# A change to a kernel

A Trainium2 kernel in raw Bass. Each change is traced through the code before it is run; then its result is given, and at the end why.

## The inputs

From the reference program:

~~~python
D_MODEL = 1024
BATCH = 1
SEQ = 512
DEPTH = 1
D_MIX = 2 * D_MODEL
D_CONV = D_MIX // 2
D_LRU = D_MIX - D_CONV
CONV_GROUPS = 8
LRU_HEADS = 8
LRU_HEAD_DIM = D_LRU // LRU_HEADS
CONV_KERNEL = 31
SHORT_CONV = 4
LRU_C = 8.0
D_IN = 3 * D_CONV + 2 * D_LRU
EPS = 1e-6
N_META = 16
GRID_W = 64
Q_BLOCK = 128
ROPE_THETA = 10000.0
MLA_HEADS = 4
Q_LORA = 256
KV_LORA = 128
NOPE_DIM = 128
ROPE_DIM = 64
V_DIM = 128
QK_DIM = NOPE_DIM + ROPE_DIM
GQA_HEADS = 4
GQA_KV_HEADS = 2
GQA_DIM = 128
AXIAL_HALF = GQA_DIM // 2
MLA_WIDTH = MLA_HEADS * V_DIM
GQA_WIDTH = GQA_HEADS * GQA_DIM
MIX_WIDTH = MLA_WIDTH + GQA_WIDTH
IN_SPLITS = (Q_LORA, KV_LORA, ROPE_DIM, GQA_HEADS * GQA_DIM, GQA_KV_HEADS * GQA_DIM, GQA_KV_HEADS * GQA_DIM)
IN_COLS = sum(IN_SPLITS)
IN_OFFSETS = tuple(int(o) for o in np.cumsum(IN_SPLITS)[:-1])
N_EXPERTS = 32
TOP_K = 4
D_FF = D_MODEL
SWIGLU_LIMIT = 7.0
SWIGLU_ALPHA = 1.702
RMS_EPS = 1e-6
LN_EPS = 1e-5
DEEPNORM_ALPHA = (2.0 * DEPTH) ** 0.25
def setup_inputs(seed=0):
    out = dict(first_inputs(seed))
    for name, value in second_inputs(seed + 1).items():
        if name != "x":
            out[name + "_2"] = value
    return out
def setup_inputs(seed=0):
    import zlib
    import numpy as np
    out = dict(_drawn_inputs(seed))
    spreads = {}
    factors = {'dw_b': 4.444,
     'cln_b': 6.888,
     'pw2_b': 3.803,
     'br': 8.0,
     'bi': 4.67,
     'g_q_a_2': 4.67,
     'g_q_gqa_2': 5.606,
     'g_k_gqa_2': 5.089,
     'b_router_2': 3.538,
     'b_gate_up_2': 8.0,
     'b_down_2': 6.41,
     'ln2_b_2': 2.853}
    for name, (base, spread) in spreads.items():
        noise = np.random.default_rng([zlib.crc32(name.encode()), seed]).standard_normal(out[name].shape)
        drawn = base * np.exp(spread * noise) if base else spread * noise
        out[name] = __import__('jax').numpy.asarray(drawn.astype(out[name].dtype))
    for name, factor in factors.items():
        out[name] = (out[name] * factor).astype(out[name].dtype)
    return out
~~~

## The kernel

This version passes the check below. Parts that the changes do not touch are left out, as marked.

~~~python
from contextlib import ExitStack
import math
import concourse.bass as bass
from concourse import mybir
F32 = mybir.dt.float32
F32R = mybir.dt.float32r
I32 = mybir.dt.int32
U32 = mybir.dt.uint32
ALU = mybir.AluOpType
ACT = mybir.ActivationFunctionType
AX = mybir.AxisListType
P = 128
# ... lines 13 to 24 left out
E = 32
TOPK = 4
# ... lines 27 to 30 left out
NONE = 4096.0
# ... lines 32 to 90 left out
def program(nc, a, out, h1_dram, y_dram):
    slot_rows = nc.dram_tensor("slot_rows", (P * BLOCKS, 2), F32, kind="Internal").ap()
    slot_blocks = slot_rows.rearrange("(p b) w -> p b w", b=BLOCKS)
    with ExitStack() as ctx:
        sems = {}
        def sig(name):
            if name not in sems:
                sems[name] = ctx.enter_context(nc.semaphore(name))
            return sems[name]
        def sb(name, shape, dt=F32):
            return ctx.enter_context(nc.sbuf_tensor(name, shape, dt))
        ps = ctx.enter_context(nc.psum_tensor("ps", [P, 8, 512], F32))
# ... lines 103 to 117 left out
        with nc.sbuf_tensor("arena_head", [P, R_FROM], F32):
            with nc.sbuf_tensor("arena_r", [P, R_TO - R_FROM], F32R) as arena_r:
# ... lines 120 to 251 left out
        gT = m3.take(T, of=arena_r)
# ... lines 253 to 267 left out
        gates = m3.take(TC, TOPK)
        dcur = m3.take(TC, 2)
        cum3 = m3.take(E)
        oh1 = gsig[:, 0, :].rearrange("p (t n) -> p t n", t=TC)
# ... lines 272 to 302 left out
        idx_first = sb("idx_first", [P, 2], I32)
        slot_first = sb("slot_first", [P, 2])
        idx_g, idx_s, gate_s = slots[:, 0:1].bitcast(I32), slots[:, 2:3].bitcast(I32), slots[:, 3:4]
        pair_rows = slots[:, 4:36].rearrange("p (j w) -> p j w", w=2)
# ... lines 307 to 507 left out
        def _(pool):
# ... lines 509 to 533 left out
            pool.wait_ge(sig("slots_made"), 2)
# ... lines 535 to 589 left out
            def store_pairs(lo, hi):
                for j in range(lo, hi):
                    nc.gpsimd.indirect_dma_start(out=slot_rows, out_offset=bass.IndirectOffsetOnAxis(row_at[:, j:j + 1], 0), in_=pair_rows[:, j, :],
                                                 in_offset=None, bounds_check=last_slot, oob_is_err=True).then_inc(sig("slots_stored"), 16)
            pool.wait_ge(sig("idx0_ready"), 1)
            gather(idx_first[:, 0:1])
            pool.wait_ge(sig("oh_ready"), 1)
# ... lines 597 to 611 left out
            pool.wait_ge(sig("slots_made"), 3)
            store_pairs(0, 2)
            pool.wait_ge(sig("idx0_ready"), 4)
            pool.wait_ge(sig("xt_ps"), 2)
            gather(idx_first[:, 1:2])
            store_pairs(2, 8)
            pool.wait_ge(sig("y_ready"), 1)
            pool.wait_ge(sig("idx0_ready"), 3)
# ... lines 620 to 655 left out
        def _(pe):
# ... lines 657 to 690 left out
                    for x_, w_ in ((0, 0), (0, 1), (1, 0)):
                        for dst, kk in keys:
                            i = mm(dst, mine[0][x_], mine[1][w_][:, kk], start=((x_, w_) == (0, 0)), stop=(hh >= HM and x_ == 1))
                    if hh < HM:
                        first, part = qpT[qt][-1] if hh >= qpT[qt][-1][0] else qpT[qt][0]
                        j = hh - first
                        for kr in (krT, krT_lo):
                            for dst, kk in keys:
                                i = mm(dst, part[:, j // 2, j % 2, :], kr[:, kk], start=False, stop=(kr is krT_lo))
                    i.then_inc(sig("scores_ps"), 1)
                def turn(u):
                    if u >= 1:
                        pe.wait_ge(sig("probT"), 2 * u)
                    pe.wait_ge(sig("prob"), u + 1)
                    for c in range(TC):
                        i = nc.tensor.transpose(ps[:, 4, c * P:(c + 1) * P], pr[:, u % 2, c * P:(c + 1) * P], IDENT)
                    i = nc.tensor.transpose(ps[0:META, 5, 0:P], pr[:, u % 2, T:L], IDENT)
                    i.then_inc(sig("probT_ps"), 1)
                def weigh(u):
                    hh, qt = UNITS[u]
                    pe.wait_ge(sig("probT"), 2 * (u + 1))
                    if u >= 2:
                        pe.wait_ge(sig("o_taken"), u - 1)
                    for c in range(LC):
                        r = rows_of(c)
                        if hh < HM:
                            val = vm[0:r, c, hh * P:(hh + 1) * P]
                        else:
                            val = zC[0:r, c, 256 + (hh - HM) // 2 * P:256 + ((hh - HM) // 2 + 1) * P]
                        i = mm(ps[:, 6 + u % 2, 0:P], pT[0:r, u % 2, c * P:(c + 1) * P], val, start=(c == 0), stop=(c == LC - 1))
                    i.then_inc(sig("o_ps"), 1)
                pe.wait_ge(sig("qk_lo"), LO_END)
                scores(0)
                scores(1)
                for u in range(len(UNITS)):
                    turn(u)
                    if u >= 1:
                        weigh(u - 1)
                    if u >= len(UNITS) - 2:
                        turn_o(u - len(UNITS) + 2)
                    if u + 2 < len(UNITS):
                        scores(u + 2)
                weigh(len(UNITS) - 1)
            def turn_o(t):
                pe.wait_ge(sig("o_norm"), 2 * (t + 1))
                for k in range(KD):
                    i = nc.tensor.transpose(ps[:, TURN_BANK[t] + k // 4, (k % 4) * P:(k % 4 + 1) * P], o_tok[:, t, k * P:(k + 1) * P], IDENT)
                i.then_inc(sig("oT_ps"), 1)
            def item_index(one, bank):
                for c in range(TC):
                    i = mm(ps[:, bank, 0:2], one[:, c, :], dcur[:, c, :], start=(c == 0), stop=(c == TC - 1))
                i.then_inc(sig("idx_ps"), 1)
            def turn(x, bank):
                for k in range(4):
                    i = nc.tensor.transpose(ps[:, bank, k * P:(k + 1) * P], x[:, k * P:(k + 1) * P], IDENT)
                return i
            def experts(pe):
                def running(lo, hi, lhs, cols, start, stop):
                    return mm(ps[:, 3 if lo < TC else 2, lo % TC * E:(lo % TC + hi - lo) * E], cst(lhs), cols, start=start, stop=stop)
                every = routed.rearrange("p t e -> p (t e)")
                pe.wait_ge(sig("masks"), TC)
                running(0, 3, "before", every[:, 0:3 * E], True, False)
                running(1, 3, "ones", every[:, 0:2 * E], False, False)
                running(2, 3, "ones", every[:, 0:E], False, True)
                running(3, 4, "ones", cum3, True, False)
                pe.wait_ge(sig("masks"), TC + 1)
                running(3, 4, "before", routed[:, 3, :], False, True).then_inc(sig("lists_ps"), 1)
                running(4, 5, "ones", cum3, True, False)
                running(4, 5, "ones", routed[:, 3, :], False, True).then_inc(sig("lists_ps"), 1)
                pe.wait_ge(sig("masks"), TC + 2)
                pe.wait_ge(sig("pads_zero"), 6)
                for c in range(TC):
                    i = nc.tensor.transpose(ps[:, 5, c * P:(c + 1) * P], gm4[:, c, :], IDENT)
                    if c < 2:
                        i.then_inc(sig(("hi_used", "lo_used")[c]), (SPLITS, SPLITS // 2)[c])
# ... lines 766 to 774 stand in the diff
                pe.wait_ge(sig("over_ready"), 2)
# ... lines 776 to 781 stand in the diff
                n_items = pe.value_load(nint[0:1, 0:1], min_val=E, max_val=E + 16)
                with pe.Fori(0, n_items) as i:
                    def product(c, banks, lhs, k, x_, w_, start, stop):
                        w = split[:, w_, c % SPLITS, :]
                        for q in range(2):
                            m = mm(ps[:, banks + q, :], lhs[:, x_, k, :], w[:, q * 512:(q + 1) * 512], start=start, stop=stop)
                        return m
                    def pair(p, banks, lhs, k, start, stop):
                        for n_ in range(2):
                            c = 2 * p + n_
                            pe.wait_ge(sig("hi_ready"), i * CHUNKS + (c + 1))
                            product(c, banks, lhs, k + n_, 0, 0, start and n_ == 0, False)
                            if p == 10 and n_ == 0:
                                pe.wait_ge(sig("at_lo"), i * 2 + 4)
                            product(c, banks, lhs, k + n_, 1, 0, False, False).then_inc(sig("hi_used"), 1)
                            if p == 9 and n_ == 0:
                                turns_within()
                        pe.wait_ge(sig("lo_ready"), i * PAIRS + (LEAD + p + 1))
                        product(2 * p, banks, lhs, k, 0, 1, False, False)
                        product(2 * p + 1, banks, lhs, k + 1, 0, 1, False, stop).then_inc(sig("lo_used"), 1)
                    def turns_within():
                        pe.wait_ge(sig("act_ready"), i * 2 + 2)
                        turn(actv[:, 512:1024], 6).then_inc(sig("at_ps"), 1)
                        pe.wait_ge(sig("gathered"), i * 16 + 32)
                        turn(xe[:, 0:512], 7).then_inc(sig("xt_ps"), 1)
                        turn(xe[:, 512:1024], 1).then_inc(sig("xt_ps"), 1)
                    pe.wait_ge(sig("xt_lo"), i * 2 + 2)
                    for half in range(2):
# ... lines 810 to 815 stand in the diff
                                    pe.wait_ge(sig("eo_ready"), i + 1)
                                for q in range(2):
                                    mm(ps[:, 2 * half + q, :], eo[:], bgu[:, half * D + q * 512:half * D + (q + 1) * 512], start=False, stop=False)
                            if half == 1 and p == 2:
                                pe.wait_ge(sig("act_ready"), i * 2 + 1)
                                turn(actv[:, 0:512], 6).then_inc(sig("at_ps"), 1)
                            pair(4 * half + p, 2 * half, xTs, 2 * p, p == 0, p == 3)
                    pe.wait_ge(sig("y_ready"), i + 1)
                    for p in range(4):
                        if p == 0:
                            pe.wait_ge(sig("at_lo"), i * 2 + 3)
                        if p == 2:
                            pe.wait_ge(sig("at_hi"), i * 2 + 2)
                        pair(8 + p, 4, aTs, 2 * p, p == 0, p == 3)
                def shares(t):
                    for q in range(2):
                        mm(ps[:, SUM_BANK[t] + q, :], gT[:, t * P:(t + 1) * P], bdown[:, q * 512:(q + 1) * 512], start=True, stop=False)
                def rows_so_far(t, lo, hi):
                    pe.wait_ge(sig(f"side{t}_in"), 16 * (2 * N_MOD // 4 + 1))
                    for q in range(lo, hi):
                        mm(ps[:, SUM_BANK[t] + q, :], IDENT, ybuf[t][:, q * 512:(q + 1) * 512], start=False, stop=False)
                def last_item(t, part):
                    for q in range(2):
                        i = mm(ps[:, SUM_BANK[t] + q, :], oh_last[:, t, :], y_last[part][:, q * 512:(q + 1) * 512], start=False, stop=(part == 1))
                    return i
                shares(0)
                rows_so_far(0, 0, 2)
                wait_alone(pe, sig("y_ready"), n_items + 1)
                pe.wait_ge(sig("oh_ready"), 3)
                last_item(0, 0)
                wait_alone(pe, sig("xt_lo"), n_items * 2 + 2)
                shares(1)
                rows_so_far(1, 0, 1)
                wait_alone(pe, sig("y_ready"), n_items + 2)
                last_item(0, 1).then_inc(sig("sum_ps"), 1)
                rows_so_far(1, 1, 2)
                for t in range(1, TC):
                    if t > 1:
                        shares(t)
                        rows_so_far(t, 0, 2)
                    last_item(t, 0)
                    last_item(t, 1).then_inc(sig("sum_ps"), 1)
            pe.wait_ge(sig("crep"), 1)
            for kk in range(KD):
                pe.wait_ge(sig("xsq"), kk + 1)
                mm(ps[:, 4, :], crep[:, 0, :], rep[:, kk % 2, :], start=(kk == 0), stop=(kk == KD - 1)).then_inc(sig("xsq_summed"), 1)
            pe.wait_ge(sig("const_in"), 16)
            def mod_columns(g):
                for m in range(KD):
                    if m % 2 == 0:
                        pe.wait_ge(sig("mod_used"), MOD_DONE[4 * g + 3] - 3 + m // 2)
                    i = mm(ps[:, 5 + g, m:m + 1], mod_acc[:, g * D + m * P:g * D + (m + 1) * P], ONE, start=True, stop=True)
                i.then_inc(sig("mod_cols"), 1)
            def first_products(part):
                w = first_tile.rearrange("p (k n) -> p k n", k=KD)
                for half in range(2):
                    for k in range(4 * part, 4 * part + 4):
                        if half == 0:
                            pe.wait_ge(sig("hT"), k + 1)
                        i = mm(ps[:, half, :], w[:, k, half * P:(half + 1) * P], hT[:, k, :], start=(k == 0), stop=(k == KD - 1))
                    if part == 1:
                        i.then_inc(sig("u_ready"), 1)
            mod_columns(0)
            pe.wait_ge(first_ready, 16)
            first_products(0)
            mod_columns(1)
            first_products(1)
            def split_tile(s):
                pe.wait_ge(sig("w_hi"), split_count(s))
                pe.wait_ge(sig("w_lo"), split_count(s))
                return split_parts(s)
            THREE = ((0, 0), (1, 0), (0, 1))
            def gate_rows(n):
                if n == 0:
                    pe.wait_ge(sig("crep"), KD + 1)
                wait_tile(pe, T_GATE + n)
# ... lines 892 to 1159 left out
        def _(act):
# ... lines 1161 to 1416 left out
                    act.wait_ge(sig("o_ps"), u - 1)
                A(pT[:, u % 2, 0:T], ps[:, 4, :], ACT.Copy).then_inc(sig("probT"), 1)
                A(pT[0:META, u % 2, T:LC * P], ps[0:META, 5, 0:P], ACT.Copy).then_inc(sig("probT"), 1)
            def mix_high(i):
                n, kk = i // 4, i % 4
                if kk == 0:
                    wait_tile(act, T_O + n)
                    mix_free(act, n)
                    if n == 3:
                        act.wait_ge(sig("w_lo"), N_SPLIT + 4)
                dst = mix_parts(n)[0]
                A(dst[:, kk * 512:(kk + 1) * 512], tile(T_O + n)[:, kk * 512:(kk + 1) * 512], ACT.Copy,
                  scale=ch("g_o", 4 * (n // 2) + kk)).then_inc(sig("w_hi"), 1)
            def o_scale(t):
                for g in range(2):
                    act.wait_ge(sig("o_taken"), 8 * t + 4 * g + 4)
                    st.link(A(o_junk, o_tok[:, t, g * 512:(g + 1) * 512].rearrange("p (a b) -> p a b", a=2), ACT.Square, accum_out=o_ss[:, 2 * t + g:2 * t + g + 1]))
                c_ = slice(2 * t, 2 * t + 2)
                st.link(A(o_ln[:, c_], o_ss[:, c_], ACT.Ln, scale=1.0 / 512, bias=cst("eps6")))
                A(o_rstd[:, c_], o_ln[:, c_], ACT.Exp, scale=-0.5).then_inc(sig("o_rstd"), 1)
            def oT_high(t):
                act.wait_ge(sig("oT_ps"), t + 1)
                for q in range(2):
                    A(oT[t][:, 0, 4 * q:4 * q + 4, :], ps[:, TURN_BANK[t] + q, :].rearrange("p (k n) -> p k n", k=4), ACT.Copy).then_inc(sig("oT"), 1)
            def h1_rstd(t):
                act.wait_ge(sig("ln_var"), t + 1)
                st.link(A(ln_ln[:, t:t + 1], bn_mv[:, t, 1:2], ACT.Ln, bias=cst("eps5")))
                A(ln_rstd[:, t:t + 1], ln_ln[:, t:t + 1], ACT.Exp, scale=-0.5).then_inc(sig("ln_rstd"), 1)
            def h1_out(t):
                act.wait_ge(sig("h1T_ps"), t + 1)
                for q in range(2):
                    A(h1T[:, t % 2, 4 * q:4 * q + 4, :], ps[:, OUT_BANK[t] + q, :].rearrange("p (k n) -> p k n", k=4), ACT.Copy).then_inc(sig("h1T"), 1)
            probs(0)
            for u in range(len(UNITS)):
                if u + 1 < len(UNITS):
                    probs(u + 1)
                turned(u)
                if 2 <= u < 10:
                    mix_high(u - 2)
                if u % 8 == 1 and u >= 9:
                    o_scale(u // 8 - 1)
                if u >= len(UNITS) - 2:
                    oT_high(u - len(UNITS) + 2)
            o_scale(TC - 1)
            oT_high(2)
            for i in range(8, 12):
                mix_high(i)
            oT_high(3)
            for i in range(12, 16):
                mix_high(i)
            act.wait_ge(sig("bgu_in"), 32)
            act.wait_ge(sig("pads_zero"), 5)
            A(bgu[:], bgu_raw, ACT.Copy).then_inc(sig("bgu_hi"), 1)
            act.wait_ge(sig("bias_in"), 48)
            A(bdown, bdown_raw, ACT.Copy).then_inc(sig("bgu_hi"), 1)
            h1_rstd(0)
            h1_rstd(1)
            h1_out(0)
            h1_rstd(2)
            h1_out(1)
            h1_out(2)
            h1_rstd(3)
            def gate_exp(t):
                act.wait_ge(sig("best"), t + 1)
                A(gates[:, t, :], v8[:, t, 0:TOPK], ACT.Exp, bias=nv0[:, t:t + 1], accum_out=gsum[:, t:t + 1]).then_inc(sig("gate_exp"), 1)
            for t in range(TC - 1):
                gate_exp(t)
            h1_out(3)
            gate_exp(TC - 1)
            act.wait_ge(sig("gate_exp"), TC)
            A(unused, ONE, ACT.Sigmoid)
            act.wait_ge(sig("turned_gates"), 1)
            A(gT, ps[:, 5, :], ACT.Copy).then_inc(sig("gT"), 1)
            def high(x, q, bank, signal):
                A(x[:, 0, 4 * q:4 * q + 4, :], ps[:, bank, :].rearrange("p (k n) -> p k n", k=4), ACT.Copy).then_inc(signal, 1)
            for q in range(2):
# ... lines 1493 to 1498 stand in the diff
                act.wait_ge(sig("slot_s_in"), n * 16 + 16)
                A(ysb, ps[:, 4:6, :].rearrange("p a b -> p (a b)"), ACT.Copy, scale=gate_s[:]).then_inc(sig("y_ready"), 1)
            with act.Fori(0, n_items) as i:
                def split_high(lo, hi):
                    for c in range(lo, hi):
                        if c % 2 == 0:
                            j = c // 2
                            act.wait_ge(tile_ready[j % SLOTS], i * 32 + 16 * (loads_before[j % SLOTS] + j // SLOTS + 1))
                        act.wait_ge(sig("hi_used"), i * CHUNKS + (c + 1))
                        if c % 2 == 0:
                            act.wait_ge(sig("lo_ready"), i * PAIRS + (c // 2 + 1))
                        A(split[:, 0, c % SPLITS, :], chunk(c), ACT.Copy).then_inc(sig("hi_ready"), 1)
                def sigmoid(half):
                    act.wait_ge(sig("lo_used"), i * PAIRS + (4 * (half + 1) + SPLITS // 2))
                    gu = ps[:, 2 * half:2 * half + 2, :].rearrange("p b (n o) -> p (b n) o", o=2)
                    A(glu[:, half, :], gu[:, :, 0], ACT.Relu, scale=-1.0, bias=top).then_inc(sig("glu_ready"), 1)
                    act.wait_ge(sig("glu_ready"), i * 2 + (half + 1))
                    A(gsig[:, half, :], glu[:, half, :], ACT.Sigmoid, scale=-SWALPHA, bias=sig_top).then_inc(sig("gsig_ready"), 1)
                split_high(0, 4)
                output(i)
                split_high(4, 12)
                sigmoid(0)
                split_high(12, 16)
                act.wait_ge(sig("at_ps"), i * 2 + 1)
                high(aTs, 0, 6, sig("at_hi"))
                split_high(16, 19)
                sigmoid(1)
                split_high(19, 22)
                act.wait_ge(sig("at_ps"), i * 2 + 2)
                high(aTs, 1, 6, sig("at_hi"))
                for q in range(2):
                    act.wait_ge(sig("xt_ps"), i * 2 + 3 + q)
                    high(xTs, q, 7 - 6 * q, sig("xt_hi"))
                split_high(22, 24)
            act.wait_ge(sig("lo_used"), n_items * PAIRS + SPLITS // 2)
            act.wait_ge(sig("slot_s_in"), n_items * 16 + 16)
            A(y_last[0], ps[:, 4:6, :].rearrange("p a b -> p (a b)"), ACT.Copy, scale=gate_s[:]).then_inc(sig("y_ready"), 1)
            nc.scalar.preload_act_table_set("natural_log_exp_and_others")
            def last_rstd(t):
                act.wait_ge(sig("ln_var"), TC + t + 1)
                st.link(A(ln_ln[:, t:t + 1], bn_mv[:, t, 1:2], ACT.Ln, bias=eps5y))
                A(ln_rstd[:, t:t + 1], ln_ln[:, t:t + 1], ACT.Exp, scale=-0.5).then_inc(sig("ln_rstd"), 1)
            for t in range(TC - 1):
                last_rstd(t)
                act.wait_ge(sig("ln2_vec"), t + 1)
                act.wait_ge(sig("ln_rstd"), TC + t + 1)
                A(ybuf[t], ybuf[t], ACT.Copy, scale=ln_rstd[:, t:t + 1]).then_inc(sig("ln2_normed"), 1)
            last_rstd(TC - 1)
        @block.vector
        def _(dve):
            V = nc.vector
            st = Steps(dve, sig("dve_step"))
            dve.wait_ge(sig("c_sig"), 1)
            V.tensor_tensor(c_act, ch("c", 0, 8), c_sig, ALU.mult).then_inc(sig("vectors"), 1)
            st.link(V.tensor_scalar(lam_neg, ch("lam", 0, 8), -1.0, None, ALU.mult))
            V.tensor_tensor(lam_abs, ch("lam", 0, 8), lam_neg, ALU.max).then_inc(sig("vectors"), 1)
            dve.wait_ge(sig("vectors"), 1)
            def mod_sum(i):
                g, c0 = i // 4, i // 4 * D
                dve.wait_ge(sig(f"side{i % 4}_in"), 32 * (i // 4 + 1))
                if i > 0:
                    dve.wait_ge(sig("mod_used"), MOD_DONE[i - 1])
                for kk in range(2):
                    k = 2 * (i % 4) + kk
                    src = mod_tile(i)[:, kk * D:(kk + 1) * D]
                    if k == 0:
                        st.link(V.tensor_scalar(mod_acc[:, c0:c0 + D], src, c_act[:, k:k + 1], None, ALU.mult))
                    elif k < KD - 1:
                        j = V.scalar_tensor_tensor(mod_acc[:, c0:c0 + D], src, c_act[:, k:k + 1], mod_acc[:, c0:c0 + D], ALU.mult, ALU.add)
                        if kk == 1:
                            j.then_inc(sig("mod_used"), 1)
                        else:
                            st.link(j)
                    else:
                        for q in range(4):
# ... lines 1574 to 1585 left out
            def rest_of(lo, hi):
                for k in range(lo, hi):
                    dve.wait_ge(sig("hT_hi"), k + 1)
                    V.tensor_tensor(hT_low[k], hT[:, k, :], hT_hi[k], ALU.subtract).then_inc(sig("hT_low"), 1)
# ... lines 1590 to 1643 left out
            def weights_low(s):
# ... lines 1645 to 1648 left out
                V.tensor_tensor(lo[:, c_], tile(ring_tile(s))[:, c_], hi[:, c_], ALU.subtract).then_inc(sig("w_lo"), 1)
            def lru_vec(j):
                r, ig, s, al = (lru[:, q, :] for q in range(4))
                dve.wait_ge(sig("logs"), j + 1)
                V.tensor_tensor(r, r, s, ALU.subtract).then_inc(sig("logd"), 1)
# ... lines 1654 to 1667 left out
            V.tensor_scalar(fill_i[:, :, 0], cst("tok", TC - 1, TC).to_broadcast([P, BLOCKS]), float(P), None,
                            ALU.add).then_inc(sig("slots_made"), 1)
            V.memset(fill[:, :, 1], 0.0).then_inc(sig("slots_made"), 1)
            for n in range(N_IN):
# ... lines 1672 to 1702 left out
                else:
# ... lines 1704 to 1710 left out
                    if n == 19:
                        dve.wait_ge(sig("mod_cols"), 3)
                        for k in range(KD):
                            V.tensor_tensor(vc[:, k, :], vc[:, k, :], ps[:, 4, :], ALU.subtract).then_inc(sig("v_pass"), 1)
# ... lines 1715 to 1722 left out
                        for k in range(KD):
                            dve.wait_ge(sig("v_act"), 2 * KD + k + 1)
                            V.tensor_tensor(vc_lo[k], vc[:, k, :], vc_hi[k], ALU.subtract).then_inc(sig("v_pass"), 1)
# ... lines 1726 to 1732 left out
            for k in range(4, KD):
                dve.wait_ge(sig("parts_hi"), k - 3)
                V.tensor_tensor(ylru_lo[k], ylru[:, k, :], ylru_hi[k], ALU.subtract).then_inc(sig("parts"), 1)
# ... lines 1736 to 1740 left out
            for n in range(N_PW2):
# ... lines 1742 to 1744 left out
                for m in (2 * n, 2 * n + 1):
                    dve.wait_ge(sig("parts_hi"), 4 + m + 1)
                    V.tensor_tensor(scs_lo[m], scs[:, m, :], scs_hi[m], ALU.subtract).then_inc(sig("parts"), 1)
                weights_low(n + 2)
            for k in range(4):
                dve.wait_ge(sig("parts_hi"), 4 + KD + k + 1)
                V.tensor_tensor(ylru_lo[k], ylru[:, k, :], ylru_hi[k], ALU.subtract).then_inc(sig("parts"), 1)
# ... lines 1752 to 1792 left out
            def norm_apply(i):
                t = ORDER[i]
                r = rows_of(t)
                for q in range(2):
                    c_ = slice(q * 512, (q + 1) * 512)
                    src = h_half[:, t, :] if q == 0 and t < TC else h[0:r, t, c_]
                    st.go(V.scalar_tensor_tensor(h[0:r, t, c_], src, bn_mv[0:r, t, 0:1], rows1[0:r, 1, c_], ALU.subtract, ALU.mult))
# ... lines 1800 to 1802 left out
            def h_low(i):
                t = ORDER[i]
                for q in range(2):
                    dve.wait_ge(sig("hT2"), max(2 * i + q + 1, 2))
                    V.tensor_tensor(hz[t][:, 1, 4 * q:4 * q + 4, :], turned_h(i, q), hz[t][:, 0, 4 * q:4 * q + 4, :], ALU.subtract).then_inc(sig("hT_lo"), 1)
# ... lines 1808 to 1845 left out
            def rotate(dst1, dst2, x1, x2_, cos, sin, t1, t2, signal=None):
                st.go(V.tensor_tensor(t1, x1, cos, ALU.mult))
                st.link(V.tensor_tensor(t2, x2_, sin, ALU.mult))
                st.link(V.tensor_tensor(dst1, t1, t2, ALU.subtract))
# ... lines 1850 to 1898 left out
            def lo_of(low_, ps_, high_):
                V.tensor_tensor(low_, ps_, high_, ALU.subtract).then_inc(sig("qk_lo"), 1)
# ... lines 1901 to 1909 left out
            def kg_low(t):
                r = rows_of(t)
                dve.wait_ge(sig("turned"), AT_C + t + 1)
                for g in range(2):
                    i = V.tensor_tensor(kgT_lo[g][:, t * P:t * P + r], ps[:, 2 + t % 2, g * P:g * P + r], kgT[:, g, t * P:t * P + r], ALU.subtract)
# ... lines 1915 to 1921 left out
            def qp_low(t):
                dve.wait_ge(sig("qkn"), QP_DONE[t])
                for first, part in qpT[t]:
                    lower = part[ROPE:P]
                    i = V.tensor_tensor(lower, rope_ps(t, first, part)[ROPE:P], lower, ALU.subtract)
                i.then_inc(sig("qk_lo"), 1)
            def rotate_qp(t):
# ... lines 1929 to 1940 left out
                st.link(V.tensor_tensor(dv[:, :, :, 0, :], both(t1), both(t2), ALU.subtract))
# ... lines 1942 to 2007 left out
            def mix_low(i):
# ... lines 2009 to 2014 left out
                V.scalar_tensor_tensor(lo[:, c_], tile(T_O + n)[:, c_], ch("g_o", 4 * (n // 2) + kk), hi[:, c_], ALU.mult, ALU.subtract).then_inc(sig("w_lo"), 1)
# ... lines 2016 to 2021 left out
            def oT_low(t):
                for q in range(2):
                    dve.wait_ge(sig("oT"), 2 * t + q + 1)
                    V.tensor_tensor(oT[t][:, 1, 4 * q:4 * q + 4, :], ps[:, TURN_BANK[t] + q, :].rearrange("p (k n) -> p k n", k=4),
                                    oT[t][:, 0, 4 * q:4 * q + 4, :], ALU.subtract).then_inc(sig("oT_lo"), 1)
# ... lines 2027 to 2046 left out
            V.tensor_tensor(bgu[E:2 * E, :], bgu_raw[E:2 * E, :], bgu[E:2 * E, :], ALU.subtract).then_inc(sig("bgu_lo"), 1)
            V.tensor_tensor(bdown[2 * E:3 * E, :], bdown_raw[2 * E:3 * E, :], bdown[2 * E:3 * E, :], ALU.subtract).then_inc(sig("bgu_lo"), 1)
            def h1_norm(t):
                dve.wait_ge(sig("o_used"), (2, 3, 4, 6)[t])
                for half in range(2):
                    c_ = slice(half * 512, (half + 1) * 512)
                    st.go(V.scalar_tensor_tensor(h1[:, t, c_], h[:, t, c_], ALPHA, ps[:, OUT_BANK[t] + half, :], ALU.mult, ALU.add))
                st.wait()
                for q in range(2):
                    st.go(V.bn_stats(bn_part[:, t, 6 * q:6 * q + 6], h1[:, t, q * 512:(q + 1) * 512]))
                st.wait()
                V.bn_aggr(bn_mv[:, t, :], bn_part[:, t, :]).then_inc(sig("ln_var"), 1)
                if t == 0:
                    dve.wait_ge(sig("ln_rows_in"), 32)
                dve.wait_ge(sig("ln_var"), t + 1)
                st.link(V.scalar_tensor_tensor(h1[:, t, :], h1[:, t, :], bn_mv[:, t, 0:1], ln_rows[:, 0, :], ALU.subtract, ALU.mult))
                dve.wait_ge(sig("ln_rstd"), t + 1)
                V.scalar_tensor_tensor(h1[:, t, :], h1[:, t, :], ln_rstd[:, t:t + 1], ln_rows[:, 1, :], ALU.mult, ALU.add).then_inc(sig("h1_ready"), 1)
            def spread(x, n):
                return x.rearrange("p (m o) -> p m o", o=1).to_broadcast([P, x.shape[1], n])
            def over_k(x, n):
                return x.rearrange("p (t k) e -> p t e k", t=n)
            def choose(t):
                k_ = slice(TOPK * t, TOPK * (t + 1))
                dve.wait_ge(sig("logits_ps"), t + 1)
                st.link(V.tensor_tensor(logit[:, t, :], ps[:, OUT_BANK[t], 0:E], qk_rows[:, 2 * P:2 * P + E], ALU.add))
                st.link(V.max(v8[:, t, :], logit[:, t, :]))
                V.tensor_scalar(nv0[:, t:t + 1], v8[:, t, 0:1], -1.0, None, ALU.mult).then_inc(sig("best"), 1)
                st.link(V.max_index(i8[:, t, :], v8[:, t, :], logit[:, t, :]))
                st.link(V.tensor_copy(if4[:, k_], i8[:, t, 0:TOPK]))
                st.link(V.tensor_tensor(mk[:, k_, :], cst("iota", 0, E).rearrange("p (o e) -> p o e", o=1).to_broadcast([P, TOPK, E]),
                                        spread(if4[:, k_], E), ALU.is_equal))
                V.tensor_reduce(routed[:, t:t + 1, :], over_k(mk[:, k_, :], 1), AX.X, ALU.add).then_inc(sig("masks"), 1)
            def gates_of(lo, hi):
                n, k_ = hi - lo, slice(TOPK * lo, TOPK * hi)
                dve.wait_ge(sig("gate_exp"), hi)
                st.link(V.reciprocal(gsum[:, lo:hi], gsum[:, lo:hi]))
                st.link(V.scalar_tensor_tensor(gates[:, lo:hi, :], gates[:, lo:hi, :], 1.0 / ALPHA, spread(gsum[:, lo:hi], TOPK), ALU.mult, ALU.mult))
                st.link(V.tensor_tensor(mkt[:, k_, :], mk[:, k_, :], spread(gates[:, lo:hi, :].rearrange("p t k -> p (t k)"), E), ALU.mult))
                st.link(V.tensor_reduce(gmat[:, lo:hi, :], over_k(mkt[:, k_, :], n), AX.X, ALU.add))
                return V.tensor_copy(gm4[:, lo:hi, E:3 * E].rearrange("p t (o e) -> p t o e", o=2),
                                     gmat[:, lo:hi, :].rearrange("p t (o e) -> p t o e", o=1).to_broadcast([P, n, 2, E]))
            def one_hot(dst, expert):
                V.tensor_tensor(dst, cst("iota").rearrange("p (o e) -> p o e", o=1).to_broadcast([P, TC, P]),
                                posm[:, :, expert:expert + 1].to_broadcast([P, TC, P]), ALU.is_equal).then_inc(sig("oh_ready"), 1)
            def low(x, q, bank, signal):
                V.tensor_tensor(x[:, 1, 4 * q:4 * q + 4, :], ps[:, bank, :].rearrange("p (k n) -> p k n", k=4),
                                x[:, 0, 4 * q:4 * q + 4, :], ALU.subtract).then_inc(signal, 1)
            for t in range(TC - 1):
                h1_norm(t)
            dve.wait_ge(sig("o_used"), 5)
            choose(0)
            h1_norm(TC - 1)
            for t in range(1, TC - 1):
                choose(t)
            dve.wait_ge(sig("masks"), TC - 1)
            st.link(V.tensor_tensor(cum3, routed[:, 0, :], routed[:, 1, :], ALU.add))
            V.tensor_tensor(cum3, cum3, routed[:, 2, :], ALU.add).then_inc(sig("masks"), 1)
            st.go(gates_of(0, TC - 1))
            st.go(V.tensor_scalar(dcur[:, :, 0], cst("tok"), -NONE, None, ALU.add))
            st.go(V.tensor_scalar(spare, cst("tok", TC - 1, TC), float(P), None, ALU.add))
            st.go(V.tensor_copy(pair_rows_i[:, :, 0].rearrange("p (t k) -> p t k", t=TC), spread(cst("tok"), TOPK)))
            st.go(V.memset(top, LIMIT))
            st.go(V.memset(eps5y, EPS_LN2 / ALPHA ** 2))
            st.link(V.tensor_scalar(over_b, cst("over_t"), 1.0 / P, NONE / P, ALU.mult, ALU.add))
            st.go(V.scalar_tensor_tensor(over_b, cst("over_e"), 4.0, over_b, ALU.mult, ALU.add))
            st.go(V.memset(sig_top, SWALPHA * LIMIT))
            st.go(V.tensor_copy(eint[0:1, 0:E], cst("iota", 0, E)[0:1, :]))
            st.go(V.tensor_scalar(bint[0:1, 0:E], cst("iota", 0, E)[0:1, :], 4.0, None, ALU.mult))
            V.memset(glu[:, 0, 0:1], 0.0).then_inc(sig("lin_ready"), 2)
            V.memset(glu[:, 1, 0:1], 0.0).then_inc(sig("at_lo"), 2)
            both_rows(V.tensor_tensor, 0)
            V.memset(mark[:, 1:2], 0.0).then_inc(sig("lo_ready"), LEAD)
            st.wait()
            choose(TC - 1)
            gates_of(TC - 1, TC).then_inc(sig("masks"), 1)
            dve.wait_ge(sig("masks"), TC + 2)
            st.go(V.tensor_copy(dcur[:, :, 1], gm4[:, :, 0]))
            dve.wait_ge(sig("lists_ps"), 1)
# ... lines 2126 to 2132 stand in the diff
            dve.wait_ge(sig("idx_ps"), 1)
# ... lines 2134 to 2148 stand in the diff
            st.link(V.tensor_tensor(ftmp, feq, over_b, ALU.mult))
# ... lines 2150 to 2158 stand in the diff
            dve.wait_ge(sig("lin_ready"), 2)
            dve.wait_ge(sig("at_lo"), 2)
            dve.wait_ge(sig("list_ready"), 1)
            n_items = dve.value_load(nint[0:1, 0:1], min_val=E, max_val=E + 16)
            with dve.Fori(0, n_items) as i:
                def split_low(p):
                    s_ = slice(2 * p % SPLITS, 2 * p % SPLITS + 2)
                    dve.wait_ge(sig("hi_ready"), i * CHUNKS + (2 * p + 2))
                    dve.wait_ge(sig("lo_used"), i * PAIRS + (p + 1))
                    V.tensor_tensor(split[:, 1, s_, :].rearrange("p a b -> p (a b)"), chunk_pair(p),
                                    split[:, 0, s_, :].rearrange("p a b -> p (a b)"), ALU.subtract).then_inc(sig("lo_ready"), 1)
                def clip_linear(half):
                    dve.wait_ge(sig("glu_ready"), i * 2 + (half + 1))
                    gu = ps[:, 2 * half:2 * half + 2, :].rearrange("p b (n o) -> p (b n) o", o=2)
                    V.tensor_scalar(actv[:, half * 512:(half + 1) * 512], gu[:, :, 1], LIMIT, -LIMIT, ALU.min, ALU.max)
                def gate_part(half):
                    gu = ps[:, 2 * half:2 * half + 2, :].rearrange("p b (n o) -> p (b n) o", o=2)
                    dve.wait_ge(sig("gsig_ready"), i * 2 + (half + 1))
                    V.scalar_tensor_tensor(gsig[:, half, :], gu[:, :, 0], LIMIT, gsig[:, half, :], ALU.min, ALU.mult).then_inc(sig("lin_ready"), 1)
                def activation(half):
                    a_ = actv[:, half * 512:(half + 1) * 512]
                    dve.wait_ge(sig("lin_ready"), i * 2 + (half + 3))
                    V.scalar_tensor_tensor(a_, a_, 1.0, gsig[:, half, :], ALU.add, ALU.mult).then_inc(sig("act_ready"), 1)
                for p in range(4):
                    split_low(p)
                split_low(4)
                split_low(5)
                clip_linear(0)
                gate_part(0)
                activation(0)
                split_low(6)
                split_low(7)
                dve.wait_ge(sig("at_hi"), i * 2 + 1)
                low(aTs, 0, 6, sig("at_lo"))
                split_low(8)
                clip_linear(1)
                gate_part(1)
                activation(1)
                split_low(9)
                dve.wait_ge(sig("at_hi"), i * 2 + 2)
                low(aTs, 1, 6, sig("at_lo"))
                split_low(10)
                split_low(11)
                for q in range(2):
                    dve.wait_ge(sig("xt_hi"), i * 2 + 3 + q)
                    low(xTs, q, 7 - 6 * q, sig("xt_lo"))
            dve.wait_ge(sig("ln_rows_in"), 64)
            wait_alone(dve, sig("slot_s_in"), n_items * 16 + 16)
            st.link(V.tensor_copy(last_rows, idx_s))
            for t in range(TC):
                i = V.tensor_scalar(oh_last[:, t, :], cst("iota"), float(t * P), last_rows, ALU.add, ALU.is_equal)
            i.then_inc(sig("oh_ready"), 1)
            wait_alone(dve, sig("y_ready"), n_items + 1)
            V.scalar_tensor_tensor(y_last[1], ps[:, 4:6, :].rearrange("p a b -> p (a b)"), gate_s[:], y_last[0], ALU.mult, ALU.subtract).then_inc(sig("y_ready"), 1)
            def last_stats(t):
                dve.wait_ge(sig("sum_ps"), t + 1)
                for q in range(2):
                    st.go(V.bn_stats(bn_part[:, t, 6 * q:6 * q + 6], ps[:, SUM_BANK[t] + q, :]))
                st.wait()
                V.bn_aggr(bn_mv[:, t, :], bn_part[:, t, :]).then_inc(sig("ln_var"), 1)
            def last_gain(t):
                sums = ps[:, SUM_BANK[t]:SUM_BANK[t] + 2, :].rearrange("p a b -> p (a b)")
                dve.wait_ge(sig("ln_var"), TC + t + 1)
                V.scalar_tensor_tensor(ybuf[t], sums, bn_mv[:, t, 0:1], ln_rows[:, 0, :], ALU.subtract, ALU.mult).then_inc(sig("ln2_vec"), 1)
            for t in range(TC):
                last_stats(t)
                last_gain(t)
            x = ybuf[TC - 1]
            dve.wait_ge(sig("ln2_vec"), TC)
            dve.wait_ge(sig("ln_rstd"), 2 * TC)
            for q in range(2):
                c_ = slice(q * 512, (q + 1) * 512)
                V.scalar_tensor_tensor(x[:, c_], x[:, c_], ln_rstd[:, TC - 1:TC], ln_rows[:, 1, c_], ALU.mult, ALU.add).then_inc(sig("ln2_vec"), 1)
def _chunks(v):
    return v.reshape(-1, P).T
# ... lines 2234 to 2243 left out
def _constants():
# ... lines 2245 to 2256 left out
    put("over_t", (np.tile([1, 2, 3], E) * P - NONE)[None, :])
    t, k = np.divmod(np.arange(16), TOPK)
    put("dst", k[None, :] * T + t[None, :] * P + p[:, None] - NONE)
# ... lines 2260 to 2305 left out
~~~

## The check

Each version is built for the chip and then run in the instruction-level simulator with its race detector on. The run must end, and the outputs must be finite and agree with the reference within bounds. A version can fail by a data race, a semaphore race, a deadlock, NaN or inf, wrong values, a read of memory that it has not written, or a refusal by the build. The simulator fills memory that was never written with NaN and refuses most reads of bytes that still belong to an earlier tile. The race detector takes semaphore waits and drains, with what follows from them, as order. Queue order serves between TensorE's matmuls and transposes, except in the row-tile case below; on another engine it does not order a compute instruction's write after an earlier compute instruction's read, whatever the distance. It also counts as data races, when nothing orders them, two engines on one PSUM bank and 32-partition quadrant, reads included; two matmuls from different row tiles of one tiling mode into one bank and quadrant; and two Pool instructions in which different Q7 cores both read or both write the same 16 partitions, the cores being counted from each operand's start partition. A wait on an engine's compute instruction covers its earlier compute instructions. Most reads of SBUF or PSUM bytes last written under another tensor's name are refused, padding included.

## Change 1, to the kernel above

~~~diff
--- before.py
+++ after.py
@@ -766,9 +766,7 @@
                 i.then_inc(sig("turned_gates"), 1)
                 pe.wait_ge(sig("oh_ready"), 1)
                 item_index(oh, 7)
-                pe.wait_ge(sig("oh_ready"), 2)
-                item_index(oh1, 1)
-                pe.wait_ge(sig("idx0_ready"), 4)
+                pe.wait_ge(sig("idx0_ready"), 3)
                 pe.wait_ge(sig("gathered"), 16)
                 turn(xe[:, 0:512], 7).then_inc(sig("xt_ps"), 1)
                 turn(xe[:, 512:1024], 1).then_inc(sig("xt_ps"), 1)
@@ -776,6 +774,8 @@
                 for q in range(2):
                     i = mm(ps[:, 3, q * E:(q + 1) * E], evb[0:E, q, :], cst("ident", 0, E, E), start=True, stop=True)
                 i.then_inc(sig("lists_ps"), 1)
+                pe.wait_ge(sig("oh_ready"), 2)
+                item_index(oh1, 6)
                 pe.wait_ge(sig("gT"), 2)
                 pe.wait_ge(sig("bgu_lo"), 2)
                 pe.wait_ge(sig("list_ready"), 1)
@@ -810,6 +810,7 @@
                         pe.wait_ge(sig("lin_ready"), i * 2 + (half + 1))
                         if half == 1:
                             pe.wait_ge(sig("list_ready"), 3)
+                            pe.wait_ge(sig("idx0_ready"), 4)
                         for p in range(4):
                             if p == 1:
                                 if half == 0:
@@ -1493,6 +1494,7 @@
                 act.wait_ge(sig("xt_ps"), q + 1)
                 high(xTs, q, 7 - 6 * q, sig("xt_hi"))
             act.wait_ge(sig("list_ready"), 1)
+            act.wait_ge(sig("gT"), 2)
             n_items = act.value_load(nint[0:1, 0:1], min_val=E, max_val=E + 16)
             def output(n):
                 act.wait_ge(sig("lo_used"), n * PAIRS + SPLITS // 2)
@@ -2126,7 +2128,6 @@
             st.link(V.scalar_tensor_tensor(posm.rearrange("p t e -> p (t e)"), ps[:, 3, 0:TC * E], 1.0, routed.rearrange("p t e -> p (t e)"), ALU.add, ALU.mult))
             st.link(V.tensor_scalar(posm, posm, -1.0, None, ALU.add))
             one_hot(oh, 0)
-            one_hot(oh1, 1)
             dve.wait_ge(sig("lists_ps"), 2)
             for t in range(3):
                 st.go(V.tensor_scalar(flags[:, :, t], ps[:, 2, 0:E], float(P * (t + 1)), None, ALU.is_gt))
@@ -2134,15 +2135,11 @@
             V.tensor_scalar(idx_first[:, 0:1], ps[:, 7, 0:1], NONE, None, ALU.add).then_inc(sig("idx0_ready"), 1)
             V.tensor_scalar(slot_first[:, 0:1].bitcast(I32), ps[:, 7, 0:1], NONE, spare, ALU.add, ALU.min).then_inc(sig("idx0_ready"), 1)
             V.tensor_copy(slot_first[:, 1:2], ps[:, 7, 1:2]).then_inc(sig("idx0_ready"), 1)
+            V.tensor_copy(pair_rows[:, :, 1], gates.rearrange("p t k -> p (t k)")).then_inc(sig("slots_made"), 1)
             st.wait()
             fl = flags.rearrange("p e t -> p (e t)")
             st.link(V.tensor_tensor_scan(fsum, cst("ones", 0, 96), fl, 0.0, ALU.mult, ALU.add))
             V.tensor_scalar(nint[0:1, :], fsum[0:1, 95:96], float(E), None, ALU.add).then_inc(sig("list_ready"), 1)
-            V.tensor_copy(pair_rows[:, :, 1], gates.rearrange("p t k -> p (t k)")).then_inc(sig("slots_made"), 1)
-            dve.wait_ge(sig("gT"), 1)
-            V.tensor_tensor(gT[E:2 * E, :], ps[E:2 * E, 5, :], gT[E:2 * E, :], ALU.subtract).then_inc(sig("gT"), 1)
-            dve.wait_ge(sig("idx_ps"), 2)
-            V.tensor_scalar(idx_first[:, 1:2], ps[:, 1, 0:1], NONE, None, ALU.add).then_inc(sig("idx0_ready"), 1)
             st.link(V.scalar_tensor_tensor(feq, fsum, cst("part1"), fl, ALU.is_equal, ALU.mult))
             st.link(V.tensor_tensor(ftmp, feq, cst("over_e"), ALU.mult))
             st.link(V.tensor_reduce(ev, ftmp, AX.X, ALU.add))
@@ -2150,9 +2147,14 @@
             st.link(V.tensor_reduce(bv, ftmp, AX.X, ALU.add))
             for q, x in enumerate((ev, bv)):
                 V.tensor_scalar(evb[:, q, :], cst("ones"), x, None, ALU.mult).then_inc(sig("over_ready"), 1)
+            one_hot(oh1, 1)
+            dve.wait_ge(sig("gT"), 1)
+            V.tensor_tensor(gT[E:2 * E, :], ps[E:2 * E, 5, :], gT[E:2 * E, :], ALU.subtract).then_inc(sig("gT"), 1)
             for q in range(2):
                 dve.wait_ge(sig("xt_hi"), q + 1)
                 low(xTs, q, 7 - 6 * q, sig("xt_lo"))
+            dve.wait_ge(sig("idx_ps"), 2)
+            V.tensor_scalar(idx_first[:, 1:2], ps[:, 6, 0:1], NONE, None, ALU.add).then_inc(sig("idx0_ready"), 1)
             dve.wait_ge(sig("lists_ps"), 3)
             V.tensor_copy(eint[0:1, E:], ps[0:1, 3, 0:E]).then_inc(sig("list_ready"), 1)
             V.tensor_copy(bint[0:1, E:], ps[0:1, 3, E:2 * E]).then_inc(sig("list_ready"), 1)
~~~

### Trace

1. The hunks, in order.
- PE: `item_index(oh1, 1)` and its `oh_ready` 2 wait leave; the `idx0_ready` wait goes from 4 to 3.
- PE: `oh_ready` 2 and `item_index(oh1, 6)` come after the third `lists_ps` matmuls; bank 6.
- PE loop: `idx0_ready` 4 added at `half == 1`.
- ACT: `gT` 2 added before the expert loop.
- DVE: `one_hot(oh1, 1)` leaves its early place.
- DVE: the `pair_rows` copy (`slots_made`) moves up; the `gT` subtract and the `idx_first[:, 1:2]` write leave.
- DVE: `one_hot(oh1, 1)` and the `gT` subtract come after `evb`; `idx_first[:, 1:2]` comes after `low(xTs)` and reads bank 6.

2. Is there a cycle? New DVE order: `idx0_ready` 1..3, `list_ready` 1, `over_ready` 2, `oh_ready` 2, `gT` 2, wait `xt_hi` 1 and 2, wait `idx_ps` 2, `idx0_ready` 4. PE needs `idx0_ready` 3 and `gathered` 16 for `xt_ps` 1 and 2, then `over_ready` 2 and `oh_ready` 2 for `idx_ps` 2. Both arrive before DVE's `xt_hi` wait. ACT's `high(xTs)` precedes its new `gT` 2 wait, and `gT` 1 comes from ACT earlier. Pool stops at `idx0_ready` 4 after its first gather, so `gathered` 16 is already on its way. Its second gather is needed only at `i * 16 + 32` in `turns_within`. Do `eo_ready` 1 or `y_ready` 1 depend on Pool passing that wait? The line that raises `eo_ready` is left out, and ACT's `output(0)` raises `y_ready` 1; even so `idx0_ready` 4 needs nothing from the PE loop. No cycle shows.

3. Bank 7, first turn. DVE reads `ps[:, 7, ...]` in three instructions, giving `idx0_ready` 1, 2, 3. PE overwrites bank 7 after waiting for 3. Ordered. Bank 1 no longer holds an index, so the dropped wait for 4 guarded nothing else there. Earlier DVE reads of `OUT_BANK` in `choose` precede `idx0_ready` 3 on DVE and are covered.

4. Bank 6, new write. The last earlier readers are ACT (`h1_out`) and DVE (`choose`, `h1_norm`). PE has waited `oh_ready` 2, a later DVE instruction. For ACT: `masks` TC+2 follows `gates_of`, which waited `gate_exp` TC, issued after `h1_out(3)`. Covered. DVE reads bank 6 after `idx_ps` 2, the second increment. The next write is `turn(actv[:, 0:512], 6)` at `half == 1 and p == 2`, trip 0, after the new `idx0_ready` 4 wait; later trips pass it at once. The Trainium skill, "PSUM — Partial Sum Buffer", forbids two engines on one bank and quadrant at once; ACT touches bank 6 only after `at_ps` 1, beyond that wait.

5. Bank 5. DVE's `gT` subtract reads `ps[E:2 * E, 5, :]` after `gT` 1, so after ACT's copy. PE writes banks 4 and 5 in the loop after `gT` 2. ACT's `output(0)` reads `ps[:, 4:6, :]` after `lo_used` `SPLITS // 2`, an early preset from a transpose, so it could overlap the delayed subtract. The added `act.wait_ge(sig("gT"), 2)` separates them.

6. `oh1 = gsig[:, 0, :]`. DVE writes it, PE reads it after `oh_ready` 2. ACT's `sigmoid(0)` overwrites `gsig[:, 0, :]` after `lo_used` `4 + SPLITS // 2`, raised by loop matmuls later than `item_index`; a wait on PE covers its earlier instructions. `posm` was linked long before. Pool waits `oh_ready` 1, still raised by `one_hot(oh, 0)` alone. Value 3 remains the final `oh_last`. The increments keep their order: 1, 2, 3.

7. The `pair_rows` copy. It reads `gates`, linked in `gates_of`. Its neighbours write `slot_first` and `fsum`, other bytes. `slots_made` 1 and 2 come from early DVE fills; Pool waits for 2 at line 534 and for 3 later. Can increment 3 land unordered with the wait for 2? The copy still follows the `idx_ps` 1 wait as before, and only `st.wait()`, the linked scan and `nint` no longer precede it; all increments come from one in-order DVE queue, so value 2 is always the memset.

8. Removed waits. `gT` 1 and `idx_ps` 2 both reappear before their readers. Before, `feq`, `ftmp`, `ev`, `evb` sat behind them. What they implied: ACT's bank 5 copy done, PE's `item_index` done. Those instructions write none of `gT`, `oh`, `dcur` by name; whether `feq`, `ftmp` or `evb` share arena bytes with them is in lines left out. They still follow `idx_ps` 1 and `lists_ps` 2. PE's bank 3 matmuls follow `over_ready` 2, after DVE's `posm` read.

9. Second gather into `xe`: Pool waits `idx0_ready` 4 and `xt_ps` 2, so the index is written and the turns have read `xe`. DVE int write of `idx_first` from fp32 PSUM: one PSUM input, SBUF output, legal. Values are unchanged: the group in bank 6 opens with `start=(c == 0)`.

10. No printed line shows a fault. The riskiest new access is the DVE read of `ps[:, 6, 0:1]` against the loop's turn into bank 6, closed by `pe.wait_ge(sig("idx0_ready"), 4)`; next is bank 5, closed by ACT's `gT` 2. Remaining risk lies in unprinted aliasing. The version should pass.

Verdict before the run: it passes the check (chance of passing: 77 in 100).

### Result

The version passed the check. It also gave the right result on a Trainium2 chip.

## Why change 1 passed

A near version failed with a data race:

~~~text
PsumBankConflict: PSUM bank conflict (core 0): Activation READ(ps) and the earlier DVE READ(ps) both use PSUM bank 5, partitions 32-63, and nothing orders them: the earlier instruction is DVE instruction #977 and engine Activation is only synchronized with DVE instructions through #968.
Prior Instruction I-7954 : DVE TensorTensor wait:S[gT]>=1 out=[dt.float32r@arena_r_set+836688:[[25504, 32], [1, 512]]] in=[dt.float32@ps_set+133632:[[4096, 32], [1, 512]], dt.float32r@arena_r_set+836688:[[25504, 32], [1, 512]]] op=AluOpType.subtract  update:S[gT]++1
[cut]
~~~

From that version to this one:

~~~diff
--- before.py
+++ after.py
@@ -1495,4 +1495,5 @@
                 high(xTs, q, 7 - 6 * q, sig("xt_hi"))
             act.wait_ge(sig("list_ready"), 1)
+            act.wait_ge(sig("gT"), 2)
             n_items = act.value_load(nint[0:1, 0:1], min_val=E, max_val=E + 16)
             def output(n):
~~~

The change delays `V.tensor_tensor(gT[E:2 * E, :], ps[E:2 * E, 5, :], ...)` until after the `evb` writes and `one_hot(oh1, 1)`. With E = 32 it reads bank 5, partitions 32 to 63, as the message states.

The part of the message shown does not print the ScalarE instruction. It is likely `output(0)`, which reads `ps[:, 4:6, :]` on trip 0. Its waits are `lo_used` at `SPLITS // 2`, preset by a gate transpose, and `slot_s_in` 16. In the near version ScalarE was synchronized with DVE only through #968, likely the `nint` write behind `list_ready` 1; the subtract is #977.

The Trainium skill, "PSUM — Partial Sum Buffer", states that two engines on one bank and quadrant collide, read against read included, with wrong data on trn2. The message agrees.

`act.wait_ge(sig("gT"), 2)` closes it: increment 1 is ScalarE's copy, increment 2 is the subtract itself. The original kernel also raised `list_ready` 1 before the subtract, so that wait did not protect it. There the subtract preceded `idx0_ready` 4, for which PE waited before `turn(xe[:, 0:512], 7)`; ScalarE waits for the `xt_ps` which that turn raises, so it came after the subtract. The change lowers PE's wait to 3 and cuts that chain. Pool's wait for `idx0_ready` 4 is still in the near version, so it did not order the two.

Bank 6 is ordered by `pe.wait_ge(sig("idx0_ready"), 4)` before the loop's turn, and also by PE's waits there for `list_ready` 3 and `act_ready` 1, which DVE raises after its read of bank 6; no run without the new wait is shown.

The trace in hindsight. Step 5 decided it: it named the delayed subtract, `output(0)` on bank 5, the preset `lo_used` and the closing `gT` 2 wait. Step 3 looked only at bank 1 when it weighed the dropped wait for `idx0_ready` 4: through `xt_ps` that wait had also ordered the subtract before `output(0)`. Step 10 credits bank 6's order to the new wait alone, though `list_ready` 3 gives it too. Step 10 ranked bank 6 first and bank 5 second; the near version's run confirms the bank 5 risk.

Steps 2 and 8 rested on left-out lines: the line that raises `eo_ready` 1, and the aliasing of `feq`, `ftmp` and `evb`. The pass settles both doubts for the simulated run. Step 7 rested on the producer of `slots_made` being the printed DVE lines; the check found no semaphore race.

To carry over. When a read of a PSUM bank is moved later on one engine, list the other engines' next accesses to that bank and quadrant, reads included. Check that a wait reaches the moved instruction, above all on a loop's first trip, where a preset count may satisfy the usual wait.
